# Moving the expert down-projection weight loads from the sync queue to the GpSimd queue, for the first experts and the dynamic loop

A Trainium2 kernel in raw Bass, reviewed for correctness before it was run.

## The reference

~~~python
import math
import jax, jax.numpy as jnp
from jax import lax
import numpy as np
D_MODEL = 1024
BATCH = 1
SEQ = 256
DEPTH = 1
N_META = 16
D_SSM = D_MODEL // 2
SSM_GROUP = 16
N_SSM_GROUPS = D_SSM // SSM_GROUP
SSM_STATE = 64
D_CONV = D_MODEL // 2
CONV_WIDTH = 31
N_EXPERTS = 32
TOP_K = 4
D_EXPERT = D_MODEL
SWIGLU_LIMIT = 7.0
SWIGLU_ALPHA = 1.702
RMS_EPS = 1e-6
LN_EPS = 1e-5
DT_MIN = 1e-3
DT_MAX = 1e-1
D_IN_PROJ = D_SSM + 2 * D_CONV + 2 * D_MODEL
kernel_name = "hybrid_s5_conformer_moe_block"
def _rmsnorm(x, g):
    xf = x.astype(jnp.float32)
    y = xf * lax.rsqrt(jnp.mean(xf * xf, axis=-1, keepdims=True) + RMS_EPS)
    return (y * g.astype(jnp.float32)).astype(x.dtype)
def _layernorm(x, g, b):
    xf = x.astype(jnp.float32)
    mu = jnp.mean(xf, axis=-1, keepdims=True)
    var = jnp.mean(jnp.square(xf - mu), axis=-1, keepdims=True)
    y = (xf - mu) * lax.rsqrt(var + LN_EPS)
    return (y * g.astype(jnp.float32) + b.astype(jnp.float32)).astype(x.dtype)
def _ssm_combine(left, right):
    ar_i, ai_i, br_i, bi_i = left
    ar_j, ai_j, br_j, bi_j = right
    return (ar_j * ar_i - ai_j * ai_i,
            ar_j * ai_i + ai_j * ar_i,
            ar_j * br_i - ai_j * bi_i + br_j,
            ar_j * bi_i + ai_j * br_i + bi_j)
def _s5_branch(u, a_re, a_im, log_dt, b_re, b_im, c_re, c_im, d_skip):
    bsz, seq_len, _ = u.shape
    uf = u.astype(jnp.float32).reshape(bsz, seq_len, N_SSM_GROUPS, SSM_GROUP)
    a_re = a_re.astype(jnp.float32)
    a_im = a_im.astype(jnp.float32)
    dt = jnp.exp(log_dt.astype(jnp.float32))[:, None]
    decay = jnp.exp(a_re * dt)
    abar_re = decay * jnp.cos(a_im * dt)
    abar_im = decay * jnp.sin(a_im * dt)
    den = a_re * a_re + a_im * a_im
    nr = abar_re - 1.0
    coef_re = (nr * a_re + abar_im * a_im) / den
    coef_im = (abar_im * a_re - nr * a_im) / den
    bu_re = jnp.einsum('blgh,gph->lbgp', uf, b_re.astype(jnp.float32))
    bu_im = jnp.einsum('blgh,gph->lbgp', uf, b_im.astype(jnp.float32))
    drive_re = coef_re * bu_re - coef_im * bu_im
    drive_im = coef_re * bu_im + coef_im * bu_re
    ar = jnp.broadcast_to(abar_re, (seq_len, 1, N_SSM_GROUPS, SSM_STATE))
    ai = jnp.broadcast_to(abar_im, (seq_len, 1, N_SSM_GROUPS, SSM_STATE))
    _, _, s_re, s_im = lax.associative_scan(_ssm_combine, (ar, ai, drive_re, drive_im), axis=0)
    y = (jnp.einsum('lbgp,ghp->blgh', s_re, c_re.astype(jnp.float32))
         - jnp.einsum('lbgp,ghp->blgh', s_im, c_im.astype(jnp.float32)))
    y = y.reshape(bsz, seq_len, D_SSM) + d_skip.astype(jnp.float32) * u.astype(jnp.float32)
    return y.astype(u.dtype)
def _conformer_branch(conv_in, dw_w, dw_b, ln_g, ln_b, w_conv_out):
    val, gate = jnp.split(conv_in, 2, axis=-1)
    c = val * jax.nn.sigmoid(gate)
    c = lax.conv_general_dilated(
        c, dw_w.astype(c.dtype), window_strides=(1,), padding=[(CONV_WIDTH - 1, 0)],
        dimension_numbers=('NWC', 'WIO', 'NWC'), feature_group_count=D_CONV) + dw_b.astype(c.dtype)
    c = _layernorm(c, ln_g, ln_b)
    c = jax.nn.silu(c)
    return c @ w_conv_out
def _hybrid_mixer(h, w_in, a_re, a_im, log_dt, b_re, b_im, c_re, c_im, d_skip,
                  w_s5_lin, w_s5_gate, dw_w, dw_b, ln_g, ln_b, w_conv_out, w_out):
    z = h @ w_in
    s1 = D_SSM
    s2 = s1 + 2 * D_CONV
    s3 = s2 + D_MODEL
    u_s5, conv_in, gate_a, gate_b = z[..., :s1], z[..., s1:s2], z[..., s2:s3], z[..., s3:]
    ya = jax.nn.gelu(_s5_branch(u_s5, a_re, a_im, log_dt, b_re, b_im, c_re, c_im, d_skip), approximate=False)
    ya = (ya @ w_s5_lin) * jax.nn.sigmoid(ya @ w_s5_gate)
    yb = _conformer_branch(conv_in, dw_w, dw_b, ln_g, ln_b, w_conv_out)
    merged = jax.nn.sigmoid(gate_a) * ya + jax.nn.sigmoid(gate_b) * yb
    return merged @ w_out
def _moe(h, router_w, router_b, w_gate_up, b_gate_up, w_down, b_down):
    bsz, seq_len, d = h.shape
    hf = h.reshape(bsz * seq_len, d)
    logits = (hf @ router_w + router_b).astype(jnp.float32)
    top_val, top_idx = lax.top_k(logits, TOP_K)
    probs = jax.nn.softmax(top_val, axis=-1)
    combine = jnp.sum(jax.nn.one_hot(top_idx, N_EXPERTS, dtype=jnp.float32) * probs[..., None], axis=1)
    combine = combine.astype(h.dtype)
    out = jnp.zeros_like(hf)
    for e in range(N_EXPERTS):
        gu = hf @ w_gate_up[e] + b_gate_up[e]
        g, lin = gu[:, :D_EXPERT], gu[:, D_EXPERT:]
        g = jnp.minimum(g, SWIGLU_LIMIT)
        lin = jnp.clip(lin, -SWIGLU_LIMIT, SWIGLU_LIMIT)
        act = g * jax.nn.sigmoid(SWIGLU_ALPHA * g) * (lin + 1.0)
        out = out + combine[:, e:e + 1] * (act @ w_down[e] + b_down[e])
    return out.reshape(bsz, seq_len, d)
def setup_inputs(seed: int = 0) -> dict:
    key = jax.random.key(seed)
    ks = jax.random.split(key, 32)
    f32 = jnp.float32
    nrm = lambda k, shape, scale: scale * jax.random.normal(k, shape, f32)
    G, P, H = N_SSM_GROUPS, SSM_STATE, SSM_GROUP
    a_im = jnp.broadcast_to(math.pi * jnp.arange(P, dtype=f32), (DEPTH, G, P))
    return {
        "x": jax.random.normal(ks[0], (BATCH, SEQ, D_MODEL), f32),
        "meta_tokens": nrm(ks[1], (N_META, D_MODEL), 1.0),
        "norm_mix_g": 1.0 + nrm(ks[2], (DEPTH, D_MODEL), 0.02),
        "w_in": nrm(ks[3], (DEPTH, D_MODEL, D_IN_PROJ), D_MODEL ** -0.5),
        "ssm_a_re": -0.5 + nrm(ks[4], (DEPTH, G, P), 0.01),
        "ssm_a_im": a_im + nrm(ks[5], (DEPTH, G, P), 0.01),
        "ssm_log_dt": jax.random.uniform(ks[6], (DEPTH, G), f32, math.log(DT_MIN), math.log(DT_MAX)),
        "ssm_b_re": nrm(ks[7], (DEPTH, G, P, H), (2.0 * H) ** -0.5),
        "ssm_b_im": nrm(ks[8], (DEPTH, G, P, H), (2.0 * H) ** -0.5),
        "ssm_c_re": nrm(ks[9], (DEPTH, G, H, P), (2.0 * P) ** -0.5),
        "ssm_c_im": nrm(ks[10], (DEPTH, G, H, P), (2.0 * P) ** -0.5),
        "ssm_d": nrm(ks[11], (DEPTH, D_SSM), 1.0),
        "w_s5_lin": nrm(ks[12], (DEPTH, D_SSM, D_MODEL), D_SSM ** -0.5),
        "w_s5_gate": nrm(ks[13], (DEPTH, D_SSM, D_MODEL), D_SSM ** -0.5),
        "conv_dw_w": nrm(ks[14], (DEPTH, CONV_WIDTH, 1, D_CONV), CONV_WIDTH ** -0.5),
        "conv_dw_b": nrm(ks[15], (DEPTH, D_CONV), 0.02),
        "conv_ln_g": 1.0 + nrm(ks[16], (DEPTH, D_CONV), 0.02),
        "conv_ln_b": nrm(ks[17], (DEPTH, D_CONV), 0.02),
        "w_conv_out": nrm(ks[18], (DEPTH, D_CONV, D_MODEL), D_CONV ** -0.5),
        "w_out": nrm(ks[19], (DEPTH, D_MODEL, D_MODEL), D_MODEL ** -0.5),
        "norm_ffn_g": 1.0 + nrm(ks[20], (DEPTH, D_MODEL), 0.02),
        "router_w": nrm(ks[21], (DEPTH, D_MODEL, N_EXPERTS), D_MODEL ** -0.5),
        "router_b": nrm(ks[22], (DEPTH, N_EXPERTS), 0.01),
        "w_gate_up": nrm(ks[23], (DEPTH, N_EXPERTS, D_MODEL, 2 * D_EXPERT), D_MODEL ** -0.5),
        "b_gate_up": nrm(ks[24], (DEPTH, N_EXPERTS, 2 * D_EXPERT), 0.02),
        "w_down": nrm(ks[25], (DEPTH, N_EXPERTS, D_EXPERT, D_MODEL), D_EXPERT ** -0.5),
        "b_down": nrm(ks[26], (DEPTH, N_EXPERTS, D_MODEL), 0.02),
        "norm_final_g": 1.0 + nrm(ks[27], (D_MODEL,), 0.02),
    }
def reference(x, meta_tokens, norm_mix_g, w_in, ssm_a_re, ssm_a_im, ssm_log_dt, ssm_b_re, ssm_b_im,
              ssm_c_re, ssm_c_im, ssm_d, w_s5_lin, w_s5_gate, conv_dw_w, conv_dw_b, conv_ln_g, conv_ln_b,
              w_conv_out, w_out, norm_ffn_g, router_w, router_b, w_gate_up, b_gate_up, w_down, b_down,
              norm_final_g):
    bsz = x.shape[0]
    meta = jnp.broadcast_to(meta_tokens[None].astype(x.dtype), (bsz, N_META, D_MODEL))
    h = jnp.concatenate([meta, x], axis=1)
    for i in range(DEPTH):
        h = h + _hybrid_mixer(_rmsnorm(h, norm_mix_g[i]), w_in[i], ssm_a_re[i], ssm_a_im[i], ssm_log_dt[i],
                              ssm_b_re[i], ssm_b_im[i], ssm_c_re[i], ssm_c_im[i], ssm_d[i],
                              w_s5_lin[i], w_s5_gate[i], conv_dw_w[i], conv_dw_b[i], conv_ln_g[i], conv_ln_b[i],
                              w_conv_out[i], w_out[i])
        h = h + _moe(_rmsnorm(h, norm_ffn_g[i]), router_w[i], router_b[i], w_gate_up[i], b_gate_up[i],
                     w_down[i], b_down[i])
    return _rmsnorm(h, norm_final_g)[:, N_META:]
_drawn_inputs = setup_inputs
def setup_inputs(seed=0):
    import zlib
    import numpy as np
    out = dict(_drawn_inputs(seed))
    spreads = {}
    factors = {'ssm_a_re': 200.0,
     'conv_ln_g': 2.796,
     'conv_ln_b': 2.812,
     'b_gate_up': 5.378,
     'b_down': 6.191,
     'norm_final_g': 30.673,
     'ssm_a_im': 64.0,
     'ssm_log_dt': 34.8,
     'ssm_b_re': 47.648,
     'ssm_b_im': 48.56,
     'ssm_c_re': 52.68,
     'ssm_c_im': 64.0,
     'router_b': 3.254}
    for name, (base, spread) in spreads.items():
        noise = np.random.default_rng([zlib.crc32(name.encode()), seed]).standard_normal(out[name].shape)
        drawn = base * np.exp(spread * noise) if base else spread * noise
        out[name] = __import__('jax').numpy.asarray(drawn.astype(out[name].dtype))
    for name, factor in factors.items():
        out[name] = (out[name] * factor).astype(out[name].dtype)
    return out
~~~

## The kernel before

This version passed the check below.

Parts that the change does not touch are left out, as marked.

~~~python
from contextlib import ExitStack
import numpy as np
import concourse.bass as bass
from concourse import mybir
F32 = mybir.dt.float32
BF16 = mybir.dt.bfloat16
I32 = mybir.dt.int32
ALU = mybir.AluOpType
ACT = mybir.ActivationFunctionType
AX_X = mybir.AxisListType.X
P = 128
D = 1024
KT = D // P
S = 256
ST = S // P
META = 16
L = S + META
DS = D // 2
MT = DS // P
NB = 16
QB = NB // MT
TAPS = 31
HALO = TAPS - 1 - META
EXP = 32
TOPK = 4
BS = 64
NBLK = EXP + (S * TOPK) // BS - 1
NBC = NBLK + 1
AHEAD = 3
TURNS = 5
EPS_RMS, EPS_LN = 1e-6, 1e-5
LIMIT, ALPHA = 7.0, 1.702
SLOT = 2048
NSLOT = 12
MSLOT = 8
SH = 4
TG = (TAPS + SH - 1) // SH
CW = HALO + L + 2
XW = S + SH * (TG - 1)
MAGIC = 1.5 * 2.0 ** 23
TWO_PI = (6.28125, 0.0019350051879882812, 3.0199159819567e-07)
LN2 = (0.693359375, -2.12194440e-4)
BIG = 9999.0
def build(nc, T, out):
    with ExitStack() as ctx:
        def sb(name, shape, dt=F32):
            return ctx.enter_context(nc.sbuf_tensor(name, shape, dt))
        def sem(name):
            return ctx.enter_context(nc.semaphore(name))
        Y_AT = NSLOT * SLOT
        G_AT = Y_AT + MT * S
        B_AT = G_AT + QB * L
        A_AT = B_AT + KT * L
# ... lines 54 to 189 left out
        blk_until = sb("blk_until", [1, EXP], I32)
        blk_last = sb("blk_last", [1, EXP], I32)
        decay, abr, abi, den, cre, cim = (sp_[:, n, :] for n in range(6))
        ps = ctx.enter_context(nc.psum_tensor("ps", [P, 8, 512], F32))
# ... lines 194 to 197 left out
        gu_in = [gu_even, [sem(f"gu_odd{n}") for n in range(AHEAD)] + gu_even[AHEAD:]]
        dn_in = [[sem(f"dn_{name}{n}") for n in range(KT)] for name in ("even", "odd")]
        pool_step, consts, tables, late_consts = sem("pool_step"), sem("consts"), sem("tables"), sem("late_consts")
        dve_step, act_step = sem("dve_step"), sem("act_step")
# ... lines 202 to 213 left out
        merge_ready, h2_ready, hf_ready = sem("merge_ready"), sem("h2_ready"), sem("hf_ready")
        h2T_act, h2T_dve, part1, rest1, part2, parts = (sem("h2T_act"), sem("h2T_dve"), sem("part1"), sem("rest1"),
                                                        sem("part2"), sem("parts"))
        logit_mm, top1, exps, masks, count_mm, pos_ready = (sem("logit_mm"), sem("top1"), sem("exps"), sem("masks"),
                                                            sem("count_mm"), sem("pos_ready"))
        plan_tr, plan_cols, plan_mm, plan_sel, plan = (sem("plan_tr"), sem("plan_cols"), sem("plan_mm"),
                                                       sem("plan_sel"), sem("plan"))
        onehot_ready, gather_mm, xT_ready = sem("onehot_ready"), sem("gather_mm"), sem("xT_ready")
        gu_done, dn_done, g1_ready, sg_ready, act_ready = (sem("gu_done"), sem("dn_done"), sem("g1_ready"),
                                                           sem("sg_ready"), sem("act_ready"))
        wsel_ready, act_tr, sel_tr, actT_ready, selT_ready = (sem("wsel_ready"), sem("act_tr"), sem("sel_tr"),
# ... lines 225 to 227 left out
        stored, bq_zero, bgu_in, rw_in, bias_parts = (sem("stored"), sem("bq_zero"), sem("bgu_in"), sem("rw_in"),
                                                      sem("bias_parts"))
        result, gated, rw_ready, h2_tr, wo_mm, final_sum = (sem("result"), sem("gated"), sem("rw_ready"),
                                                            sem("h2_tr"), sem("wo_mm"), sem("final_sum"))
        taps_ready, conv_mm, conv_sb, tap_in, shifts, cw_ready = (sem("taps_ready"), sem("conv_mm"), sem("conv_sb"),
                                                                  sem("tap_in"), sem("shifts"), sem("cw_ready"))
        scales = sem("scales")
# ... lines 235 to 238 left out
        s5g = T["w_s5_gate"][0].rearrange("(k p) n -> p k n", p=P)
        wco = T["w_conv_out"][0].rearrange("(k p) n -> p k n", p=P)
        wout = T["w_out"][0].rearrange("(k p) n -> p k n", p=P)
        in_cols = [0, 256, 512, 1024, 768, 1280] + [DS + 2 * DS + 256 * n for n in range(8)]
        loads = [w_in[:, :, c:c + 256] for c in in_cols]
        loads += [s5l[:, :, 0:512], s5g[:, :, 0:512], s5l[:, :, 512:1024], s5g[:, :, 512:1024]]
        loads += [wco[:, :, 0:512], wco[:, :, 512:1024]]
        loads += [wout[:, 2 * n:2 * n + 2, :] for n in range(4)]
        N_IN, N_LOADS = len(in_cols), len(loads)
        PE_ORDER = []
        between = {9: [("drives", 0)], 12: [("drives", 1)], 15: [("conv", 0), ("outputs", 0)], 16: [("drives", 2)],
                   18: [("conv", 1), ("outputs", 1)], 20: [("drives", 3)], 22: [("conv", 2), ("outputs", 2)],
                   24: [("outputs", 3), ("conv", 3)], 25: [("mean", 0)], 26: [("gelu", 0)]}
        for z in range(8, 2 * N_IN):
            PE_ORDER += between.get(z, []) + [("z", z)]
        def slot(n, dims):
            return view(ring, (n % MSLOT) * SLOT, *dims)
        USES = ["act"] * (2 * N_IN) + ["dve"] * (2 * KT)
        S5_USE, CO_USE = 2 * N_IN, 2 * N_IN + KT
        def emptied(eng, use):
            who = USES[use]
            eng.wait_ge(mm_act if who == "act" else mm_dve, USES[:use + 1].count(who))
        def used_up(eng, n):
            if n < N_IN:
                eng.wait_ge(mm, 2 * n + 2)
            elif n < N_IN + 4:
                eng.wait_ge(mm, S5_USE + 4 * ((n - N_IN) // 2 + 1))
            elif n < N_IN + 6:
                eng.wait_ge(mm, CO_USE + 4 * (n - N_IN - 3))
            elif n < N_LOADS - 1:
                eng.wait_ge(wo_used, n - N_IN - 5)
            else:
                eng.wait_ge(wo_mm, 2 * ST)
        gsl = [[[view(ring, k * SLOT + a * 1024, 2, 512) for a in range(2)] for k in range(KT)] for odd in range(2)]
        gwhole = [view(ring, k * SLOT, 4, 512) for k in range(KT)]
        spare = [(rC, 3072), (rF, 0), (rU, 0), (rQ, 0), (rT, 0), (rP, P)]
        for k in range(AHEAD):
            gsl[1][k] = [view(*spare[2 * k + a], 2, 512) for a in range(2)]
        DN_AT, DN_ODD = KT * SLOT, KT * 1024
        dsl = [[view(ring, DN_AT + odd * DN_ODD + k * 1024, 2, 512) for k in range(KT)] for odd in range(2)]
        block = ctx.enter_context(nc.Block())
        @block.sync
        def _(sp):
            sp.dma_start(xin[0:P, 0, :], T["x"][0, 0:P, :]).then_inc(x_in[0], 16)
            sp.dma_start(xin[0:P, 1, :], T["x"][0, P:S, :]).then_inc(x_in[1], 16)
            def load(n):
                if n >= MSLOT:
                    used_up(sp, n - MSLOT)
                dims = (KT, 256) if n < N_IN else ((MT, 512) if n < N_LOADS - 4 else (2, 1024))
                sp.dma_start(slot(n, dims), loads[n]).then_inc(slot_in[n % MSLOT], 16)
            def first_gu(e, k):
                rows = T["w_gate_up"][0, e, k * P:(k + 1) * P, :]
                if k < AHEAD:
                    for a in range(2):
                        sp.dma_start(gsl[e][k][a], rows[:, a * D:(a + 1) * D].rearrange("p (a b) -> p a b", b=512)
                                     ).then_inc(gu_in[e][k], 16)
                else:
                    sp.dma_start(gwhole[k], rows.rearrange("p (a b) -> p a b", b=512)).then_inc(gu_in[e][k], 16)
            def first_dn(e, k):
                sp.dma_start(dsl[e][k], T["w_down"][0, e, k * P:(k + 1) * P, :].rearrange("p (a b) -> p a b", b=512)
                             ).then_inc(dn_in[e][k], 16)
            sp.dma_start(xin[0:META, 2, :], T["meta_tokens"]).then_inc(x_in[2], 16)
            sp.dma_start(ldt, T["ssm_log_dt"].rearrange("o (b g) -> (o b) g", g=2)).then_inc(par_in, 16)
            sp.dma_start(arow[:, 2, :], T["ssm_a_re"].rearrange("o (b g) p -> (o b) (g p)", g=2)).then_inc(par_in, 16)
            sp.dma_start(arow[:, 3, :], T["ssm_a_im"].rearrange("o (b g) p -> (o b) (g p)", g=2)).then_inc(par_in, 16)
            for name, at, n in (("norm_mix_g", 0, 8), ("ssm_d", 8, 4), ("conv_dw_b", 12, 4), ("conv_ln_g", 16, 4),
                                ("conv_ln_b", 20, 4), ("norm_ffn_g", 24, 8)):
                sp.dma_start(rows1[at:at + n, :], T[name].rearrange("o (m p) -> (o m) p", p=P)).then_inc(rows_in, 16)
            for n, (b, c) in enumerate((("ssm_b_re", "ssm_c_re"), ("ssm_b_im", "ssm_c_im"))):
                sp.dma_start(bn[:, n, :, :], T[b][0].rearrange("g p h -> (g p) h").rearrange("(b q) h -> q b h", q=P)
                             ).then_inc(bc_in, 16)
                sp.dma_start(cn[:, n, :, :], T[c][0].rearrange("g h p -> (g h) p").rearrange("(m q) p -> q m p", q=P)
                             ).then_inc(bc_in, 16)
            for n in range(4):
                load(n)
            dw = T["conv_dw_w"][0].rearrange("j o (q c) -> (j o) q c", c=32)
            for a in range(TG):
                h = min(SH, TAPS - SH * a)
                sp.dma_start(rows2[16 * a:16 * a + 16, 0:32 * h].rearrange("q (h c) -> q h c", c=32),
                             dw[SH * a:SH * a + h].rearrange("h q c -> q h c")).then_inc(tap_in, 16)
            sp.dma_start(rows2[16 * (TG - 1):16 * TG, 96:128], dw[TAPS - 1]).then_inc(tap_in, 16)
            for n in range(4, N_IN):
                load(n)
            sp.wait_ge(glu, 1)
            for g in range(MT):
                for h in range(SH):
                    sp.dma_start(shifted[32 * h:32 * h + 32, :, g, :], cin[32 * g:32 * g + 32, :, h:h + XW]
                                 ).then_inc(shifts, 16)
            for n in range(N_IN, N_IN + 6):
                load(n)
            sp.wait_ge(drive_mm, 8 * MT)
            sp.dma_start(h2[:, 0, :], T["x"][0, 0:P, :]).then_inc(xres_in, 16)
            sp.dma_start(h2[:, 1, :], T["x"][0, P:S, :]).then_inc(xres_in, 16)
            for n in range(N_IN + 6, N_IN + 8):
                load(n)
            sp.wait_ge(y_mm, MT)
            for c in range(3):
                sp.dma_start(bgu[32 * c:32 * c + 32, :], T["b_gate_up"][0]).then_inc(bgu_in, 16)
            sp.wait_ge(y_pre, MT)
            sp.dma_start(rw, T["router_w"][0].rearrange("(k p) e -> p k e", p=P)).then_inc(rw_in, 16)
            sp.dma_start(rb, T["router_b"][0:1, :].to_broadcast([P, EXP])).then_inc(rw_in, 16)
            sp.dma_start(gffn, T["norm_ffn_g"][0:1, :].to_broadcast([P, D])).then_inc(late_in, 16)
            sp.dma_start(gfin, T["norm_final_g"].rearrange("(a n) -> a n", a=1).to_broadcast([P, D])
                         ).then_inc(late_in, 16)
            sp.wait_ge(conv_mm, MT)
            for k in range(KT):
                first_dn(0, k)
            for n in range(N_IN + 8, N_LOADS):
                load(n)
            for k in range(KT):
                used_up(sp, 2 * MSLOT + k)
                first_gu(0, k)
            sp.wait_ge(y_ready, 1)
            for h in range(2):
                sp.dma_start(ysb[64 * h:64 * h + EXP, :], T["b_down"][0, :, 512 * h:512 * h + 512]).then_inc(bdown_in, 16)
            sp.wait_ge(wo_mm, 2 * ST)
            for k in range(4):
                first_dn(1, k)
            sp.wait_ge(parts, ST)
            for k in range(4, KT):
                first_dn(1, k)
            sp.wait_ge(plan, 1)
            sp.wait_ge(plan_sel, 1)
            for k in range(AHEAD):
                first_gu(1, k)
            def used_by(e):
                return sp.value_load(blk_last[0:1, bass.ds(e, 1)], min_val=0, max_val=NBLK - 1)
            def load_gu(e, odd, first, until, last):
                for k in range(first, until):
                    sp.wait_ge(gu_done, last * KT + (k + 1))
                    rows = T["w_gate_up"][0, bass.ds(e, 1), k * P:(k + 1) * P, :]
                    if k < AHEAD:
                        for a in range(2):
                            sp.dma_start(gsl[odd][k][a], rows[:, :, a * D:(a + 1) * D].rearrange(
                                "o p (a b) -> p (o a) b", b=512)).then_inc(gu_in[odd][k], 16)
                    else:
                        sp.dma_start(gwhole[k], rows.rearrange("o p (a b) -> p (o a) b", b=512)
                                     ).then_inc(gu_in[odd][k], 16)
            def load_dn(e, odd, last):
                for k in range(KT):
                    sp.wait_ge(dn_done, last * KT + (k + 1))
                    sp.dma_start(dsl[odd][k], T["w_down"][0, bass.ds(e, 1), k * P:(k + 1) * P, :].rearrange(
                        "o p (a b) -> p (o a) b", b=512)).then_inc(dn_in[odd][k], 16)
            with sp.Fori(0, EXP // 2 - 2) as j:
                for odd in range(2):
                    last = used_by(2 * j + odd)
                    load_gu(2 * j + odd + 1, 1 - odd, AHEAD, KT, last)
                    load_dn(2 * j + odd + 2, odd, last)
                    load_gu(2 * j + odd + 2, odd, 0, AHEAD, last)
            last = used_by(EXP - 4)
            load_gu(EXP - 3, 1, AHEAD, KT, last)
            load_dn(EXP - 2, 0, last)
            load_gu(EXP - 2, 0, 0, AHEAD, last)
            last = used_by(EXP - 3)
            load_gu(EXP - 2, 0, AHEAD, KT, last)
            load_gu(EXP - 1, 1, 0, AHEAD, last)
            load_gu(EXP - 1, 1, AHEAD, KT, used_by(EXP - 2))
            load_dn(EXP - 1, 1, last)
            for c in range(ST):
                sp.wait_ge(result, c + 1)
                sp.dma_start(out[0, c * P:(c + 1) * P, :], h2[:, c, :]).then_inc(stored, 16)
            sp.wait_ge(stored, 16 * ST)
        @block.gpsimd
        def _(pool):
            n = [0]
            def link(ins):
                n[0] += 1
                ins.then_inc(pool_step, 1)
                pool.wait_ge(pool_step, n[0])
            link(nc.gpsimd.memset(ident[:, :], 0.0))
            nc.gpsimd.affine_select(out=ident[:, :], in_=ident[:, :], compare_op=ALU.not_equal, fill=1.0, base=0,
                                    pattern=[[-1, P]], channel_multiplier=1).then_inc(consts, 1)
            nc.gpsimd.memset(ones[:, :], 1.0).then_inc(consts, 1)
            nc.gpsimd.memset(invc[:, :], 1.0 / DS).then_inc(consts, 1)
            nc.gpsimd.iota(pidx[:, :], pattern=[[0, 1]], base=0, channel_multiplier=1,
                           allow_small_or_imprecise_dtypes=True).then_inc(consts, 1)
            nc.gpsimd.iota(expo[:, :], pattern=[[1, 17]], base=0, channel_multiplier=0,
                           allow_small_or_imprecise_dtypes=True).then_inc(consts, 1)
            link(nc.gpsimd.memset(seg[:, :], 1.0))
            link(nc.gpsimd.affine_select(out=seg[:, :], in_=seg[:, :], compare_op=ALU.is_ge, fill=0.0, base=0,
                                         pattern=[[-16, 8]], channel_multiplier=1))
            nc.gpsimd.affine_select(out=seg[:, :], in_=seg[:, :], compare_op=ALU.is_ge, fill=0.0, base=15,
                                    pattern=[[16, 8]], channel_multiplier=-1).then_inc(consts, 1)
            nc.gpsimd.memset(cin[:, :, 0:HALO], 0.0)
            nc.gpsimd.memset(cin[:, :, HALO + L:CW], 0.0).then_inc(consts, 1)
            nc.gpsimd.memset(bq, 0.0).then_inc(bq_zero, 1)
            pool.wait_ge(etab, 1)
            def table(q):
                if q >= 2:
                    pool.wait_ge(tab_used, q - 1)
                ct, st = cosT[q % 2], sinT[q % 2]
                def e1(t):
                    return t[:, q * QB:(q + 1) * QB, 0:17].unsqueeze(3).to_broadcast([P, QB, 17, 16])
                def e2(t):
                    return t[:, q * QB:(q + 1) * QB, 17:33].unsqueeze(2).to_broadcast([P, QB, 17, 16])
                def grid(t):
                    return t.rearrange("p j (a b) -> p j a b", b=16)
                nc.gpsimd.tensor_tensor(grid(ct), e1(ec), e2(ec), ALU.mult)
                link(nc.gpsimd.tensor_tensor(grid(tabtmp), e1(es), e2(es), ALU.mult))
                link(nc.gpsimd.tensor_tensor(grid(ct), grid(ct), grid(tabtmp), ALU.subtract))
                nc.gpsimd.tensor_tensor(grid(st), e1(es), e2(ec), ALU.mult)
                link(nc.gpsimd.tensor_tensor(grid(tabtmp), e1(ec), e2(es), ALU.mult))
                link(nc.gpsimd.tensor_tensor(grid(st), grid(st), grid(tabtmp), ALU.add))
                nc.gpsimd.engine_nop().then_inc(tables, 1)
            def tap_matrices(m):
                nc.gpsimd.tensor_tensor(wtap, sel32[:, :].unsqueeze(1).unsqueeze(1).to_broadcast([P, TG, MT, 32]),
                                        cw[:, :, MT * m:MT * m + MT].unsqueeze(3).to_broadcast([P, TG, MT, 32]),
                                        ALU.mult).then_inc(taps_ready, 1)
            table(0)
            table(1)
            pool.wait_ge(cw_ready, 1)
            tap_matrices(0)
            pool.wait_ge(mm_act, 12)
            nc.gpsimd.tensor_tensor(cin[:, :, HALO:HALO + L], cin[:, :, HALO:HALO + L], cgate, ALU.mult
                                    ).then_inc(glu, 1)
            table(2)
            for m in (1, 2, 3):
                if m == 2:
                    table(3)
                pool.wait_ge(conv_mm, m)
                tap_matrices(m)
            pool.wait_ge(bgu_in, 16 * 3)
            link(nc.gpsimd.tensor_copy(bp, bgu))
            link(nc.gpsimd.tensor_tensor(bgu, bgu, bp, ALU.subtract))
            link(nc.gpsimd.tensor_copy(bg2, bgu))
            link(nc.gpsimd.tensor_tensor(bgu, bgu, bg2, ALU.subtract))
            link(nc.gpsimd.tensor_copy(bp[32:64, :], bg2[32:64, :]))
            link(nc.gpsimd.tensor_copy(bp[64:96, :], bgu[64:96, :]))
            nc.gpsimd.engine_nop().then_inc(bias_parts, 1)
            pool.wait_ge(shifts, 16 * MT * SH)
            link(nc.gpsimd.memset(upper, 1.0))
            nc.gpsimd.affine_select(out=upper, in_=upper, compare_op=ALU.is_gt, fill=0.0, base=0,
                                    pattern=[[1, P]], channel_multiplier=-1).then_inc(late_consts, 1)
            nc.gpsimd.memset(onesb, 1.0).then_inc(late_consts, 1)
            nc.gpsimd.iota(slots, pattern=[[0, 2], [1, BS]], base=0, channel_multiplier=0,
                           allow_small_or_imprecise_dtypes=True).then_inc(late_consts, 1)
            nc.gpsimd.iota(blks, pattern=[[1, NBC]], base=0, channel_multiplier=0,
                           allow_small_or_imprecise_dtypes=True).then_inc(late_consts, 1)
            link(nc.gpsimd.memset(tri, 1.0))
            nc.gpsimd.affine_select(out=tri, in_=tri, compare_op=ALU.is_ge, fill=0.0, base=0,
                                    pattern=[[1, EXP]], channel_multiplier=-1).then_inc(late_consts, 1)
            pool.wait_ge(ln_ready, 1)
            nc.gpsimd.memset(ebias, 0.0).then_inc(late_consts, 1)
            nc.gpsimd.memset(selT, 0.0).then_inc(late_consts, 1)
            nc.gpsimd.memset(ysb, 0.0).then_inc(y_ready, 1)
            for c in range(ST):
                pool.wait_ge(part1, c + 1)
                nc.gpsimd.tensor_tensor(hr[:, c, :], hf[:, c, :], hp[:, 0, c, :], ALU.subtract).then_inc(rest1, 1)
                pool.wait_ge(part2, c + 1)
                nc.gpsimd.tensor_tensor(hp[:, 2, c, :], hr[:, c, :], hp[:, 1, c, :], ALU.subtract).then_inc(parts, 1)
            for c in range(ST):
                pool.wait_ge(final_sum, c + 1)
                nc.gpsimd.tensor_tensor(hr[:, c, :], h2[:, c, :], gfin, ALU.mult).then_inc(times_g, 1)
        @block.scalar
        def _(act):
            n = [0]
            def link(ins):
                n[0] += 1
                ins.then_inc(act_step, 1)
                act.wait_ge(act_step, n[0])
            act.wait_ge(dve_step, 1)
            link(nc.scalar.activation(ss[:, 15:16], ss[:, 14:15], ACT.Sqrt))
            for c in range(3):
                rows = P if c < 2 else META
                act.wait_ge(x_in[c], 16)
                ins = nc.scalar.activation(junk[0:rows, :], xin[0:rows, c, :], ACT.Square, accum_out=ss[0:rows, c:c + 1])
                if c < 2:
                    link(ins)
            ins.then_inc(sumsq, 1)
            act.wait_ge(ms_ready, 1)
            nc.scalar.activation(ss[:, 9:12], ss[:, 6:9], ACT.Sqrt).then_inc(root, 1)
            act.wait_ge(scales, 1)
            nc.scalar.activation(xin[:, 1, :], xin[:, 1, :], ACT.Copy, scale=ss[:, 13:14]).then_inc(normed, 1)
            act.wait_ge(par_cols, 1)
            for k in range(1, KT, 2):
                act.wait_ge(h_tr, k + 1)
                nc.scalar.activation(hT[:, k, :], ps[:, k % 4, 0:L], ACT.Copy, scale=colp[:, k:k + 1]).then_inc(h_act, 1)
            def empty_z(z):
                act.wait_ge(mm, z + 1)
                b = z % 4
                if z < 4:
                    ins = nc.scalar.copy(uT[:, z, :], ps[:, b, 0:L])
                elif z < 12:
                    m = 2 * ((z - 4) // 4) + z % 2
                    if (z - 4) % 4 < 2:
                        ins = nc.scalar.copy(cin[:, m, HALO:HALO + L], ps[:, b, 0:L])
                    else:
                        ins = nc.scalar.activation(cgate[:, m, :], ps[:, b, 0:L], ACT.Sigmoid)
                else:
                    ins = nc.scalar.activation(gates[:, z - 12, :], ps[:, b, 0:S], ACT.Sigmoid)
                ins.then_inc(mm_act, 1)
            def empty_drive(q):
                if q == 0:
                    act.wait_ge(bc_tr, 16)
                if q:
                    act.wait_ge(drive_used, q)
                for n in range(8):
                    act.wait_ge(drive_mm, 8 * q + n + 1)
                    nc.scalar.copy(drive[:, n % 2, n // 2, :], ps[:, 4 + n % 2, 0:L]).then_inc(drive_sb, 1)
            def gelu(q):
                act.wait_ge(y_pre, q + 1)
                nc.scalar.activation(ya[:, q, :], ya[:, q, :], ACT.Gelu).then_inc(ya_ready, 1)
            for z in range(4):
                empty_z(z)
            act.wait_ge(phases, 1)
            nc.scalar.activation(es[:, :, :], phase, ACT.Sin).then_inc(sines, 1)
            nc.scalar.activation(ec[:, :, :], phase, ACT.Sin, scale=0.5).then_inc(sines, 1)
            for z in range(4, 7):
                empty_z(z)
# ... lines 548 to 551 left out
            for step, m in PE_ORDER:
# ... lines 553 to 556 left out
                elif step == "conv":
                    act.wait_ge(conv_mm, m + 1)
                    if m == 0:
                        act.wait_ge(glu, 1)
# ... lines 561 to 602 left out
            nc.scalar.copy(xT, ps[:, 3, :].rearrange("p (k s) -> p k s", s=BS)).then_inc(xT_ready, 1)
            act.wait_ge(plan, 1)
            total = act.value_load(blk_until[0:1, EXP - 1:EXP], min_val=EXP, max_val=NBLK)
            def one_block(i):
                act.wait_ge(g1_ready, i + 1)
# ... lines 608 to 611 left out
                nc.scalar.copy(xT, ps[:, 3, :].rearrange("p (k s) -> p k s", s=BS)).then_inc(xT_ready, 1)
                act.wait_ge(dn_done, i * KT + KT)
                nc.scalar.copy(ysb, ps[:, 2, :]).then_inc(y_ready, 1)
            with act.Fori(0, EXP) as i:
                one_block(i)
            with act.Fori(0, (NBLK - EXP) // TURNS) as turn:
                with act.If(EXP + turn * TURNS < total):
                    with act.Fori(0, TURNS) as t:
                        with act.If(EXP + turn * TURNS + t < total):
                            one_block(EXP + turn * TURNS + t)
            for c in range(ST):
# ... lines 623 to 627 left out
        def _(dve):
# ... lines 629 to 716 left out
            TT = nc.vector.tensor_tensor
# ... lines 718 to 834 left out
            def second_norm(c):
                for h in range(2):
                    dve.wait_ge(wo_mm, 2 * c + h + 1)
                    part = h2[:, c, 512 * h:512 * h + 512]
                    TT(part, part, ps[:, 4 + 2 * c + h, :], ALU.add).then_inc(h2_ready, 1)
# ... lines 840 to 879 left out
            def ebias_for(i):
                for h in range(2):
                    ins = nc.vector.tensor_copy(ebias[:, h, BS * h:BS * h + BS],
                                                bk[:, bass.ds(i, 1)].to_broadcast([P, BS]))
                return ins
            def onehot_for():
# ... lines 886 to 904 left out
            nc.vector.tensor_copy(blk_until[:, :], ps[0:1, 2, 64:64 + EXP])
            nc.vector.tensor_scalar(blk_last[:, :], ps[0:1, 2, 64:64 + EXP], -1.0, None, ALU.add)
            dve.wait_ge(plan_mm, 1)
            link(nc.vector.tensor_copy(blk_expert[:, :], ps[0:1, 1, 128:128 + NBC]))
            link(nc.vector.tensor_scalar(blk_odd[:, :], blk_expert[:, :], 1, None, ALU.bitwise_and))
            nc.vector.engine_nop().then_inc(plan, 1)
            link(nc.vector.tensor_scalar(bk, ps[:, 1, 128:128 + NBC], pmod[:, :], None, ALU.is_equal))
            link(TT(off, blks, ps[:, 1, 192:192 + NBC], ALU.subtract))
# ... lines 913 to 924 left out
            nc.vector.engine_nop().then_inc(blk_step, 1)
            total = dve.value_load(blk_until[0:1, EXP - 1:EXP], min_val=EXP, max_val=NBLK)
            def one_block(i):
                dve.wait_ge(onehot_ready, i + 1)
# ... lines 929 to 932 left out
                dve.wait_ge(wsel_ready, i + 1)
                nc.vector.tensor_copy(cur, blkcol[:, :, bass.ds(i + 1, 1)].rearrange("p a b -> p (a b)")
                                      ).then_inc(blk_step, 1)
                dve.wait_ge(blk_step, i + 2)
# ... lines 937 to 951 left out
                nc.vector.tensor_copy(selT[64:128, 1, :], ps[64:128, 1, 0:S]).then_inc(selT_ready, 1)
            with dve.Fori(0, EXP) as i:
                one_block(i)
            with dve.Fori(0, (NBLK - EXP) // TURNS) as turn:
                with dve.If(EXP + turn * TURNS < total):
                    with dve.Fori(0, TURNS) as t:
                        with dve.If(EXP + turn * TURNS + t < total):
                            one_block(EXP + turn * TURNS + t)
            for c in range(ST):
# ... lines 961 to 975 left out
        def _(pe):
# ... lines 977 to 1022 left out
            def conv(m):
# ... lines 1024 to 1028 left out
                for a in range(TG):
                    for g in range(MT):
                        ins = nc.tensor.matmul(ps[32 * g:32 * g + 32, 7, (m % 2) * S:(m % 2) * S + S],
                                               wtap[:, a, g, :], shifted[:, m, g, SH * a:SH * a + S],
                                               start=(a == 0), stop=(a == TG - 1), tile_position=(0, 32 * g))
                ins.then_inc(conv_mm, 1)
            def mean():
                pe.wait_ge(conv_sb, MT)
# ... lines 1037 to 1119 left out
            for c in range(ST):
                for k in range(KT):
# ... lines 1122 to 1127 left out
                    for h in range(2):
                        ins = nc.tensor.matmul(ps[:, 4 + 2 * c + h, :], merged[:, k, c * P:(c + 1) * P],
                                               w[:, k % 2, 512 * h:512 * h + 512], start=(k == 0), stop=(k == KT - 1))
                        if k == KT - 1:
                            ins.then_inc(wo_mm, 1)
                    if c == 1:
                        if k % 2 and k < KT - 1:
# ... lines 1135 to 1159 left out
            def gather():
# ... lines 1161 to 1166 left out
                return ins
            def scatter(last=False):
                for c in range(ST):
                    for h in range(2):
                        ins = nc.tensor.matmul(ps[:, 4 + 2 * c + h, :], selT[:, h, c * P:(c + 1) * P], ysb,
                                               start=False, stop=False, skip_group_check=True)
                        if last:
                            ins.then_inc(scattered, 1)
            pe.wait_ge(pos_ready, 1)
# ... lines 1176 to 1178 left out
            ins.then_inc(pc_tr, 1)
            pe.wait_ge(parts, 2)
            pe.wait_ge(onehot_ready, 1)
            gather().then_inc(gather_mm, 1)
# ... lines 1183 to 1186 left out
            pe.wait_ge(bdown_in, 32)
            pe.wait_ge(plan, 1)
            total = pe.value_load(blk_until[0:1, EXP - 1:EXP], min_val=EXP, max_val=NBLK)
            def gate_up(e, odd, first, until):
                for k in range(first, until):
                    if k < AHEAD:
                        pe.wait_ge(gu_in[odd][k], e * 16 + 32 - 16 * odd)
                    else:
                        pe.wait_ge(gu_in[0][k], e * 16 + 16)
                    for a in range(2):
                        for h in range(2):
                            ins = nc.tensor.matmul(ps[64 * h:64 * h + 64, a, :], xT[:, k, :], gsl[odd][k][a][:, h, :],
                                                   start=False, stop=(k == KT - 1), skip_group_check=True,
                                                   tile_position=(0, 64 * h))
                    ins.then_inc(gu_done, 1)
            def down(e, odd):
                for k in range(KT):
                    pe.wait_ge(dn_in[odd][k], e * 8 + 16 - 8 * odd)
                    for h in range(2):
                        ins = nc.tensor.matmul(ps[64 * h:64 * h + 64, 2, :],
                                               actT[:, k % 4, 64 * (k // 4):64 * (k // 4) + 64],
                                               dsl[odd][k][:, h, :], start=(k == 0), stop=(k == KT - 1),
                                               skip_group_check=True, tile_position=(0, 64 * h))
                    ins.then_inc(dn_done, 1)
            def one_block(i):
                e = pe.value_load(blk_expert[0:1, bass.ds(i, 1)], min_val=0, max_val=EXP)
                odd = pe.value_load(blk_odd[0:1, bass.ds(i, 1)], min_val=0, max_val=1)
                pe.wait_ge(selT_ready, i + 1)
                for a in range(2):
# ... lines 1216 to 1218 left out
                pe.wait_ge(xT_ready, i + 1)
                with pe.If(odd < 1):
                    gate_up(e, 0, 0, AHEAD)
                with pe.If(odd > 0):
                    gate_up(e, 1, 0, AHEAD)
                gate_up(e, 0, AHEAD, KT)
# ... lines 1225 to 1236 left out
                pe.wait_ge(actT_ready, i + 1)
                with pe.If(odd < 1):
                    down(e, 0)
                with pe.If(odd > 0):
                    down(e, 1)
            with pe.Fori(0, EXP) as i:
                one_block(i)
            with pe.Fori(0, (NBLK - EXP) // TURNS) as turn:
                with pe.If(EXP + turn * TURNS < total):
                    with pe.Fori(0, TURNS) as t:
                        with pe.If(EXP + turn * TURNS + t < total):
                            one_block(EXP + turn * TURNS + t)
            pe.wait_ge(y_ready, total + 1)
            pe.wait_ge(selT_ready, total + 1)
            scatter(last=True)
_INS = ["x", "meta_tokens", "norm_mix_g", "w_in", "ssm_a_re", "ssm_a_im", "ssm_log_dt", "ssm_b_re", "ssm_b_im",
        "ssm_c_re", "ssm_c_im", "ssm_d", "w_s5_lin", "w_s5_gate", "conv_dw_w", "conv_dw_b", "conv_ln_g", "conv_ln_b",
        "w_conv_out", "w_out", "norm_ffn_g", "router_w", "router_b", "w_gate_up", "b_gate_up", "w_down", "b_down",
        "norm_final_g"]
def kernel(**inputs):
    import concourse.bacc as bacc
    from concourse.bass_utils import run_bass_kernel_spmd as run
    nc = bacc.Bacc("TRN2", target_bir_lowering=False, num_devices=1)
    arrays, aps = {}, {}
    for name in _INS:
        a = np.ascontiguousarray(inputs[name])
        arrays[f"in_{name}"] = a
        aps[name] = nc.dram_tensor(f"in_{name}", a.shape, mybir.dt.from_np(a.dtype), kind="ExternalInput").ap()
    out = nc.dram_tensor("out", (1, S, D), F32, kind="ExternalOutput").ap()
# ... lines 1266 to 1269 left out
~~~

## The change

The sync engine issued every weight load of the expert phase, so a `w_down` load waiting on `dn_done` held back `w_gate_up` loads whose buffers were already free. The change gives all `w_down` loads to the GpSimd queue, which is idle during the expert blocks. Experts 0 and 1 are loaded into `dsl[0]` and `dsl[1]` as soon as those regions are free. A single loop of 15 trips then refills them for experts 2 to 31, reading `blk_last` itself for the release point of each buffer.

~~~diff
--- before.py
+++ after.py
@@ -293,11 +293,8 @@
                         sp.dma_start(gsl[e][k][a], rows[:, a * D:(a + 1) * D].rearrange("p (a b) -> p a b", b=512)
                                      ).then_inc(gu_in[e][k], 16)
                 else:
                     sp.dma_start(gwhole[k], rows.rearrange("p (a b) -> p a b", b=512)).then_inc(gu_in[e][k], 16)
-            def first_dn(e, k):
-                sp.dma_start(dsl[e][k], T["w_down"][0, e, k * P:(k + 1) * P, :].rearrange("p (a b) -> p a b", b=512)
-                             ).then_inc(dn_in[e][k], 16)
             sp.dma_start(xin[0:META, 2, :], T["meta_tokens"]).then_inc(x_in[2], 16)
             sp.dma_start(ldt, T["ssm_log_dt"].rearrange("o (b g) -> (o b) g", g=2)).then_inc(par_in, 16)
             sp.dma_start(arow[:, 2, :], T["ssm_a_re"].rearrange("o (b g) p -> (o b) (g p)", g=2)).then_inc(par_in, 16)
             sp.dma_start(arow[:, 3, :], T["ssm_a_im"].rearrange("o (b g) p -> (o b) (g p)", g=2)).then_inc(par_in, 16)
@@ -339,25 +336,16 @@
             sp.dma_start(rb, T["router_b"][0:1, :].to_broadcast([P, EXP])).then_inc(rw_in, 16)
             sp.dma_start(gffn, T["norm_ffn_g"][0:1, :].to_broadcast([P, D])).then_inc(late_in, 16)
             sp.dma_start(gfin, T["norm_final_g"].rearrange("(a n) -> a n", a=1).to_broadcast([P, D])
                          ).then_inc(late_in, 16)
-            sp.wait_ge(conv_mm, MT)
-            for k in range(KT):
-                first_dn(0, k)
             for n in range(N_IN + 8, N_LOADS):
                 load(n)
             for k in range(KT):
                 used_up(sp, 2 * MSLOT + k)
                 first_gu(0, k)
             sp.wait_ge(y_ready, 1)
             for h in range(2):
                 sp.dma_start(ysb[64 * h:64 * h + EXP, :], T["b_down"][0, :, 512 * h:512 * h + 512]).then_inc(bdown_in, 16)
-            sp.wait_ge(wo_mm, 2 * ST)
-            for k in range(4):
-                first_dn(1, k)
-            sp.wait_ge(parts, ST)
-            for k in range(4, KT):
-                first_dn(1, k)
             sp.wait_ge(plan, 1)
             sp.wait_ge(plan_sel, 1)
             for k in range(AHEAD):
                 first_gu(1, k)
@@ -373,28 +361,20 @@
                                 "o p (a b) -> p (o a) b", b=512)).then_inc(gu_in[odd][k], 16)
                     else:
                         sp.dma_start(gwhole[k], rows.rearrange("o p (a b) -> p (o a) b", b=512)
                                      ).then_inc(gu_in[odd][k], 16)
-            def load_dn(e, odd, last):
-                for k in range(KT):
-                    sp.wait_ge(dn_done, last * KT + (k + 1))
-                    sp.dma_start(dsl[odd][k], T["w_down"][0, bass.ds(e, 1), k * P:(k + 1) * P, :].rearrange(
-                        "o p (a b) -> p (o a) b", b=512)).then_inc(dn_in[odd][k], 16)
             with sp.Fori(0, EXP // 2 - 2) as j:
                 for odd in range(2):
                     last = used_by(2 * j + odd)
                     load_gu(2 * j + odd + 1, 1 - odd, AHEAD, KT, last)
-                    load_dn(2 * j + odd + 2, odd, last)
                     load_gu(2 * j + odd + 2, odd, 0, AHEAD, last)
             last = used_by(EXP - 4)
             load_gu(EXP - 3, 1, AHEAD, KT, last)
-            load_dn(EXP - 2, 0, last)
             load_gu(EXP - 2, 0, 0, AHEAD, last)
             last = used_by(EXP - 3)
             load_gu(EXP - 2, 0, AHEAD, KT, last)
             load_gu(EXP - 1, 1, 0, AHEAD, last)
             load_gu(EXP - 1, 1, AHEAD, KT, used_by(EXP - 2))
-            load_dn(EXP - 1, 1, last)
             for c in range(ST):
                 sp.wait_ge(result, c + 1)
                 sp.dma_start(out[0, c * P:(c + 1) * P, :], h2[:, c, :]).then_inc(stored, 16)
             sp.wait_ge(stored, 16 * ST)
@@ -464,8 +444,14 @@
             link(nc.gpsimd.tensor_tensor(bgu, bgu, bg2, ALU.subtract))
             link(nc.gpsimd.tensor_copy(bp[32:64, :], bg2[32:64, :]))
             link(nc.gpsimd.tensor_copy(bp[64:96, :], bgu[64:96, :]))
             nc.gpsimd.engine_nop().then_inc(bias_parts, 1)
+            def first_dn(e, k):
+                pool.dma_start(dsl[e][k], T["w_down"][0, e, k * P:(k + 1) * P, :].rearrange("p (a b) -> p a b", b=512)
+                               ).then_inc(dn_in[e][k], 16)
+            pool.wait_ge(conv_mm, MT)
+            for k in range(KT):
+                first_dn(0, k)
             pool.wait_ge(shifts, 16 * MT * SH)
             link(nc.gpsimd.memset(upper, 1.0))
             nc.gpsimd.affine_select(out=upper, in_=upper, compare_op=ALU.is_gt, fill=0.0, base=0,
                                     pattern=[[1, P]], channel_multiplier=-1).then_inc(late_consts, 1)
@@ -485,8 +471,22 @@
                 pool.wait_ge(part1, c + 1)
                 nc.gpsimd.tensor_tensor(hr[:, c, :], hf[:, c, :], hp[:, 0, c, :], ALU.subtract).then_inc(rest1, 1)
                 pool.wait_ge(part2, c + 1)
                 nc.gpsimd.tensor_tensor(hp[:, 2, c, :], hr[:, c, :], hp[:, 1, c, :], ALU.subtract).then_inc(parts, 1)
+            pool.wait_ge(wo_mm, 2 * ST)
+            pool.wait_ge(parts, ST)
+            for k in range(KT):
+                first_dn(1, k)
+            pool.wait_ge(plan, 1)
+            def load_dn(e, odd, last):
+                for k in range(KT):
+                    pool.wait_ge(dn_done, last * KT + (k + 1))
+                    pool.dma_start(dsl[odd][k], T["w_down"][0, bass.ds(e, 1), k * P:(k + 1) * P, :].rearrange(
+                        "o p (a b) -> p (o a) b", b=512)).then_inc(dn_in[odd][k], 16)
+            with pool.Fori(0, EXP // 2 - 1) as j:
+                for odd in range(2):
+                    load_dn(2 * j + odd + 2, odd, pool.value_load(blk_last[0:1, bass.ds(2 * j + odd, 1)], min_val=0,
+                                                                  max_val=NBLK - 1))
             for c in range(ST):
                 pool.wait_ge(final_sum, c + 1)
                 nc.gpsimd.tensor_tensor(hr[:, c, :], h2[:, c, :], gfin, ALU.mult).then_inc(times_g, 1)
         @block.scalar
~~~

## The check

The check is the build for the chip, then a run in the instruction-level simulator with its race detector on. The run must end, and the outputs must be finite and agree with the reference within bounds. The ways it can end:

A. it passes
B. a data race: two accesses to the same memory (SBUF, PSUM or DRAM) that nothing orders, a PSUM bank conflict among them
C. a semaphore race: a wait that different increments can meet, or an increment or clear that is not ordered with a wait and can change what the wait sees
D. deadlock or hang: instructions wait on each other for ever, whether the build finds the cycle, the simulator stops, or the run times out
E. NaN or inf turns up in an output or on the way
F. wrong values: finite, but they differ from the reference by more than the check allows
G. a read of memory that was never written or still holds another tile's data, or an access out of bounds
H. the build refuses the kernel: no space, an operand or instruction that the hardware rules do not allow, or a check of the builder such as low-precision accumulation
I. the chip stops the program with an error

## The review, before the run

**`dsl[0]`, first load (least trust).** It spans ring words 16384 to 24575, slots 8 to 11, which earlier phases use.
- The old sync stream had passed `mm >= 28` (from `used_up(13)`), `y_mm >= MT`, `y_pre >= MT` and `conv_mm >= MT` before `first_dn(0, k)`.
- The pool stream waits directly for `pool.wait_ge(conv_mm, MT)`. It earlier passed `pool.wait_ge(bgu_in, 16 * 3)`. Sync issues those DMAs after `load(21)`, hence after `mm >= 28`, and after `y_mm >= MT`, so both carry over.
- This matters because `PE_ORDER` puts conv 3 before z 24, so `conv_mm` alone would not cover the last z matmuls.
- The only ordering lost is `y_pre >= MT`. The step from `y_mm` to `y_pre` appears to be the DVE adding the skip term from PSUM and `uT` into `ya`. The names suggest `uT` is in `rU` and `ya` at `Y_AT` = 24576, outside `dsl[0]`. The allocation lines are hidden, so some risk remains.
- Pool's own earlier work is complete. The table and bias steps are linked, and the last `wtap` write is covered by `taps_ready` and `conv_mm`.

**`dsl[1]`, first load.** It spans 24576 to 32767. Pool waits for `wo_mm >= 2 * ST` and `parts >= ST` before all eight pieces. Previously the first four waited only for `wo_mm`, so this is stricter. `parts` is incremented by pool's own subtractions, and waiting on it closes their reads and writes. Pool has also waited for `part1` and `part2`, which cover the DVE.

**Sync after losing waits.**
- `used_up(sp, 2 * MSLOT + 7)` is n = 23 and takes the `wo_mm` branch, so that wait survives.
- The `parts` wait is gone before `first_gu(1, k)`. Those targets are the `spare` pieces, and `plan` and `plan_sel` still guard them. The `rC` piece starts at 3072, exactly the size of three bf16 copies of [2, 1024], so `hp` most likely ends where it begins. The old `parts` wait sat only before `dsl[1]` pieces 4 to 7, which suggests `hf` and `hr` lie there.

**Loop coverage.** The old code loaded e = 2 to 29 in 14 trips, then 30 and 31 by hand. The new `Fori(0, EXP // 2 - 1)` has 15 trips, with e = 2j+odd+2 from 2 to 31. The release expert is 2j+odd = e-2, at most 29. Parity and indices agree.

**Counts.**
- Pool waits for `dn_done >= last * KT + k + 1`, which PE reaches after piece k of the last block of expert e-2.
- Each load adds 16 to `dn_in[odd][k]`. PE waits for `e * 8 + 16 - 8 * odd`: 16 for e = 0 and 1, 32 for e = 2 and 3, and 256 for e = 30 and 31, matching 16 loads per buffer.
- A refill is issued only after PE consumed the previous one, so no two DMAs share a semaphore in flight.

**`blk_last`.** The DVE writes it before the linked `blk_expert` and `blk_odd` and the `plan` nop. Pool waits for `plan`. ACT and PE already read the neighbouring `blk_until` under the same guard.

**Deadlock.**
- Conv 3 needs tap matrices that pool has already produced. It needs nothing pool issues later.
- `y_ready` and `late_consts` follow `first_dn(0)` without a cycle.
- During the blocks nobody waits on new pool compute. `times_g` follows the loop, and `final_sum` needs all blocks, whose weights the loop has already issued.

**DMA legality.** GpSimd may issue plain DMAs, and its descriptors are generated in software (the Trainium skill, "DMA: Bandwidth & Descriptors"). The access patterns are unchanged from a form the hardware queues accepted, so there is no cast. Eight loads of 128 rows of 4 KiB put only modest pressure on the descriptor rings. Register-offset sources and `value_load` on pool mirror the sync code.

**Numerics.** The bytes and the matmul order are unchanged.

A 0.83, B 0.07, C 0.02, D 0.02, E 0.005, F 0.015, G 0.01, H 0.025, I 0.005
Forecast: A.

## The result

The version passed the check. It also gave the right result on a Trainium2 chip.

## An earlier try

An earlier version of this change failed with a data race:

~~~text
RaceCondition: Single-core race (core 0)
WRITE(ring) without proper synchronization with prior op READ(ring) which is Pool instruction #79, but this WRITE is only synchronized with Pool instructions through #78. The current op is SDMA packets on SWDGE queue 0 (qPoolDynamic) engines 0,1,2,3,4,5,6,7,8,9,10,11,12,13,14,15 (#15 on engine 0).
Prior Instruction I-629 :  PL TensorTensor wait:S[part2]>=2 out=[dt.bfloat16@rC_set+5120:[[8192, 128], [1, 1024]]] in=[dt.float32@ring_set+31936:[[32960, 128], [1, 1024]], dt.bfloat16@rC_set+3072:[[8192, 128], [1, 1024]]] op=AluOpType.subtract  update:S[parts]++1
Current Instruction I-638 :  PL DMACopy out=[dt.float32@ring_set+31744:[[32960, 128], [1, 1024]]] in=[dt.float32@in_w_down_set+1966080:[[1024, 128], [1, 1024]]] queue=qPoolDynamic mode=Copy oob_is_err=True cce_op=AluOpType.bypass single_packet=False ant_dge_precooked=False  update:S[dn_odd7]+=16
~~~

From that version to this one:

~~~diff
--- before.py
+++ after.py
@@ -467,18 +467,19 @@
             nc.gpsimd.memset(ebias, 0.0).then_inc(late_consts, 1)
             nc.gpsimd.memset(selT, 0.0).then_inc(late_consts, 1)
             nc.gpsimd.memset(ysb, 0.0).then_inc(y_ready, 1)
             for c in range(ST):
                 pool.wait_ge(part1, c + 1)
                 nc.gpsimd.tensor_tensor(hr[:, c, :], hf[:, c, :], hp[:, 0, c, :], ALU.subtract).then_inc(rest1, 1)
                 pool.wait_ge(part2, c + 1)
                 nc.gpsimd.tensor_tensor(hp[:, 2, c, :], hr[:, c, :], hp[:, 1, c, :], ALU.subtract).then_inc(parts, 1)
             pool.wait_ge(wo_mm, 2 * ST)
+            pool.wait_ge(parts, ST)
             for k in range(KT):
                 first_dn(1, k)
             pool.wait_ge(plan, 1)
             def load_dn(e, odd, last):
                 for k in range(KT):
                     pool.wait_ge(dn_done, last * KT + (k + 1))
                     pool.dma_start(dsl[odd][k], T["w_down"][0, bass.ds(e, 1), k * P:(k + 1) * P, :].rearrange(
                         "o p (a b) -> p (o a) b", b=512)).then_inc(dn_in[odd][k], 16)
             with pool.Fori(0, EXP // 2 - 1) as j:
~~~

## Which parts matter

Each of these was run through the same check:

- the change without its part at lines 377 to 381 (from `def load_dn(e, odd, last):`) of the kernel before: passed the check
- the change without its part at lines 468 to 489 (from `pool.wait_ge(shifts, 16 * MT * SH)`) of the kernel before: deadlocked ("DeadlockException: Deadlock detected! / simulate(): machine quiescent with 43 timeline(s) still parked — deadlock: /   core 0 I-2850: parked on DeviceAcquire { device: Engine { engine: PE, component: WAIT_STAGE }, role: OTHER, parts: DeviceParts { mask: 65535, mode: 0 } }")

## Why

**The decisive place is the first load of `dsl[1]`.** Pool computes and then issues DMAs into memory that its own last instruction reads. The one-line difference from the earlier try settles what orders them: `pool.wait_ge(parts, ST)`.

In the failed try, I-629 is the second subtraction of trip c = 1. Its wait is `part2>=2`, and its output at rC bf16 offset 5120 is `hp[:, 2, 1, :]` (2·2048 + 1024). It reads ring words 31936 to 32959, which is `hr[:, 1, :]`. I-638 is `first_dn(1, 7)`: source offset 1966080 = 1048576 + 7·131072, semaphore `dn_odd7`. It writes words 31744 to 32767, so the two overlap on 31936 to 32767.

Both were issued by Pool, in the right program order, and that was not enough. The write was ordered only behind Pool instructions through #78, while the read was #79. `wo_mm`, which was already waited for, says nothing about #79. `parts` does, because #79 itself increments it.

**Who fills the buffers.** Leaving out all of Pool's insertions deadlocked. In that variant sync no longer loads `w_down` and Pool does not either. In code order the waiter is PE, in `down`: `pe.wait_ge(dn_in[odd][k], e * 8 + 16 - 8 * odd)`. The would-be holders are the Pool DMAs placed before and inside the new loop, and they are absent. PE thus waits for an increment that nothing gives. The printed line names PE's wait stage, not the semaphore, so this reading comes from the code.

Leaving out only the removal of sync's `def load_dn` passed. That definition alone is dead code, since its calls were still removed.

**Counts.** Each of the two buffers gets one first load and 15 refills per piece, 16·16 = 256. PE's largest wait is 30·8 + 16 = 256 and 31·8 + 8 = 256. The loop covers e = 2 to 31 and looks up the last block of e−2. Keeping the old bound of 14 trips would have left experts 30 and 31 without weights and PE waiting (not run).

**Refills.** `pool.wait_ge(dn_done, last * KT + (k + 1))` follows PE's piece k of the last block that uses the buffer. The next wait value is met only by the next load. `blk_last` is read after `pool.wait_ge(plan, 1)`, and its DVE write stands before the `plan` nop.

**`dsl[0]`, words 16384 to 24575.** Load slots use `(n % MSLOT) * SLOT`, so they end at 16383 and cannot collide. Pool keeps the old `conv_mm` wait. Sync's `y_pre` wait is no longer in front, and the passing run shows no race from that.

**The end.** `hr` is written again after the loop, over pieces 6 and 7 of `dsl[1]`. Each write waits for `final_sum`. Its producer is in lines left out, so what that wait covers cannot be read here, but the run found no race.

**Not settled.** Which tenants held `dsl[0]` before, and which wait protects each, cannot be read from the lines shown. Nor did any run isolate the `plan` or `conv_mm` waits on Pool.

## On a chip

The version also gave the right result on a Trainium2 chip, so the pass is borne out there. What a simulator pass leaves open in this change is the software-generated descriptors: the Trainium skill's page on debugging hangs lists too many descriptors for the SBUF carveout on the Pool queue as a cause of hangs. Nothing shown says whether the simulator models that limit.

## The review in hindsight

The forecast was right. The step that decided it was on `dsl[1]`: "`parts` is incremented by pool's own subtractions, and waiting on it closes their reads and writes." That is exactly the wait whose absence failed the earlier try. The guess that `hf` and `hr` lie under the late pieces is confirmed for `hr` by the race message, and so is the guess that `hp` ends at word 3072 of `rC` (bf16 offset 5120 + 1024 = 6144). The counts up to 256 and the 15-trip coverage also hold.

There are two gaps. The review placed least trust in `dsl[0]` and argued, correctly, that `mm >= 28` is inherited, for "slots 8 to 11, which earlier phases use". `slot` takes `n % MSLOT` with `MSLOT = 8`, so the loads issued through `load` stay below those words. That wait matters only if some tile from the left-out lines lives there. The riskier place was `dsl[1]`, where the issuing engine's own compute still reads the destination.

The review also treated `times_g` only as a deadlock question. It did not ask what orders the later write of `hr` behind the DMAs into `dsl[1]`.

## What to carry to other kernels

When a DMA moves to the queue of another engine, check that engine's own earlier instructions against the destination. To the race detector, program order on the issuing engine does not by itself finish its reads and writes there before the DMA writes, so look for a wait or an explicit drain that covers the last instruction touching the destination. Recheck every wait the old queue passed first, and check that each consumer wait still has a load that raises it, up to the last trip.
